# A change to a kernel

A Trainium2 kernel in Tile. Each change is traced through the code before it is run; then its result is given, and at the end why.

## The inputs

From the reference program:

~~~python
D_MODEL = 1024
BATCH = 1
SEQ = 256
DEPTH = 1
N_META = 16
D_MIX = 2 * D_MODEL
SSD_HEAD_DIM = 64
SSD_HEADS = 24
D_SSD = SSD_HEADS * SSD_HEAD_DIM
SSD_GROUPS = 4
SSD_STATE = 128
SSD_CONV = 4
SSD_CHUNK = 128
D_XBC = D_SSD + 2 * SSD_GROUPS * SSD_STATE
D_SC = D_MIX - D_SSD
SC_CONV = 3
D_IN = D_SSD + D_XBC + SSD_HEADS + 3 * D_SC
PEER_HEADS = 8
PEER_KEYS = 128
PEER_EXPERTS = PEER_KEYS * PEER_KEYS
PEER_TOPK = 16
PEER_QDIM = 256
PEER_HALF = PEER_QDIM // 2
PEER_BLOCK = 512
EPS = 1e-6
DEPTH_2 = 2
N_A_LAYERS = DEPTH_2 // 2
N_B_LAYERS = DEPTH_2 - N_A_LAYERS
HG_EXPAND = 128
HG_HEADS = D_MODEL // HG_EXPAND
HG_DV = D_MODEL // HG_HEADS
HG_CHUNK = 32
ATT_HEAD_DIM = 64
ATT_Q_HEADS = D_MODEL // ATT_HEAD_DIM
ATT_KV_HEADS = 2
ATT_GROUP = ATT_Q_HEADS // ATT_KV_HEADS
WINDOW = 128
D_FF = 2816
CONV_WIDTH = 3
F32 = jnp.float32
_drawn_inputs = setup_inputs
def setup_inputs(seed=0):
    out = dict(first_inputs(seed))
    for name, value in second_inputs(seed + 1).items():
        if name != "x":
            out[name + "_2"] = value
    return out
def setup_inputs(seed=0):
    import zlib
    import numpy as np
    out = dict(_drawn_inputs(seed))
    spreads = {}
    factors = {'hg_norm_2': 3.036,
     'hg_lb_logits_2': 7.027,
     'hg_out_norm_2': 5.064,
     'kv_norm_2': 8.0,
     'attn_norm_2': 8.0,
     'attn_sinks_2': 83.793,
     'ffn_norm_2': 2.838,
     'ffn_conv_b_2': 4.368,
     'final_norm_2': 22.842}
    for name, (base, spread) in spreads.items():
        noise = np.random.default_rng([zlib.crc32(name.encode()), seed]).standard_normal(out[name].shape)
        drawn = base * np.exp(spread * noise) if base else spread * noise
        out[name] = __import__('jax').numpy.asarray(drawn.astype(out[name].dtype))
    for name, factor in factors.items():
        out[name] = (out[name] * factor).astype(out[name].dtype)
    return out
~~~

## The kernel

This version passes the check below. Parts that the changes do not touch are left out, as marked.

~~~python
import numpy as np
from contextlib import ExitStack
import concourse.bass as bass
import concourse.tile as tile
from concourse import mybir
import concourse._compat as _compat
def _quiet(msg, *args, **kwargs):
    pass
_compat.warn_once_per_call_stack = _quiet
_compat.log.warn_once_per_call_stack = _quiet
try:
    bass.log.warn_once_per_call_stack = _quiet
except Exception:
    pass
F = mybir.dt.float32
FR = mybir.dt.float32r
U32 = mybir.dt.uint32
I32 = mybir.dt.int32
AF = mybir.ActivationFunctionType
OP = mybir.AluOpType
AX = mybir.AxisListType
EPS = 1e-6
BIG = 1e30
NFF = 22
T0 = 16
_C = {}
def _consts():
    cols, off = [], 0
    def put(name, arr):
        nonlocal off
        arr = np.asarray(arr, np.float32).reshape(128, -1)
        _C[name] = (off, arr.shape[1])
        cols.append(arr)
        off += arr.shape[1]
# ... lines 35 to 40 stand in the diff
    second = off
    lev = [np.eye(128)]
    for l in range(7):
        s = 1 << l
        same = (i[:, None] // (2 * s)) == (i[None, :] // (2 * s))
        lev.append(same & ((i[:, None] // s) % 2 == 0) & ((i[None, :] // s) % 2 == 1))
    put("lev", np.stack(lev, 1))
    d0 = i[:, None] - i[None, :]
    put("dist0", np.where(d0 >= 0, d0, BIG))
    k = np.arange(256)
    d1 = i[:, None] + 128 - k[None, :]
    put("dist1", np.where((d1 >= 0) & (d1 < 128), d1, BIG))
    return np.ascontiguousarray(np.concatenate(cols, 1)), first, second
# ... lines 54 to 67 left out
def layout(inp):
# ... lines 69 to 80 left out
    for what in MIX:
        if what == "d":
            ch.append(A(wdt, 0))
# ... lines 84 to 107 left out
    for base in (2048, 3072):
        for n in range(2):
            for q in range(4):
                ch.append(Bc(w, base + n * 512, q))
# ... lines 112 to 114 left out
    for l in range(2):
        w = g["ffn_w_up_2"][l]
        ch = []
        for i in range(NFF):
            ch.append(A(w, i * 128))
            ch.append(A(w, 2816 + i * 128))
# ... lines 121 to 130 left out
    def cols(x):
        return x.reshape(-1, 128).T
    pv = np.zeros((128, _po), np.float32)
    def put(n, arr):
        c0, wd = _P[n]
        pv[:, c0:c0 + wd] = arr.reshape(128, wd)
    put("ssd_norm", cols(g["ssd_norm_w"][0]))
    put("hg_out_norm", cols(g["hg_out_norm_2"][0]))
# ... lines 139 to 141 left out
    put("conv_w", reord(g["conv_ssd_w"][0]))
    put("conv_b", reord(g["conv_ssd_b"][0][None]))
    put("sc_w", g["conv_sc_w"][0].reshape(3, 4, 128).transpose(2, 1, 0))
    for l in range(2):
        put(f"fw{l}", g["ffn_conv_w_2"][l].reshape(3, NFF, 128).transpose(2, 1, 0))
        put(f"fb{l}", cols(g["ffn_conv_b_2"][l]))
    put("lb", g["hg_lb_logits_2"].reshape(2, 8, 128).transpose(2, 0, 1))
# ... lines 149 to 160 left out
def build(tc, a, out):
    nc = tc.nc
    top = ExitStack()
    with top:
        const = top.enter_context(tc.tile_pool(name="const", bufs=1))
        wsp = top.enter_context(tc.tile_pool(name="wsp", bufs=3))
        ps = top.enter_context(tc.tile_pool(name="ps", bufs=2, space=bass.MemoryType.PSUM))
        dram = top.enter_context(tc.tile_pool(name="dram", bufs=1, space=bass.MemoryType.DRAM))
        small = top.enter_context(tc.tile_pool(name="small", bufs=2))
        AREA = 146.25
        NB = int(AREA * 1024)
        areap = top.enter_context(tc.tile_pool(name="areap", bufs=1, reuse_waits="tile"))
        ring = areap.ring(NB, name="area")
# ... lines 174 to 177 left out
        def place(off, shape, dtype, name):
# ... lines 179 to 186 left out
            return ring.tile([128] + list(shape[1:]), dtype, name=name)
        class Pool:
            def __init__(self, lo, hi, bufs=1):
                self.off, self.hi, self.bufs, self.tags = int(lo * 1024), int(hi * 1024), bufs, {}
            def tile(self, shape, dtype, name=None, tag=None, bufs=None):
                bufs = bufs or self.bufs
                t = self.tags.get(tag or name)
                if t is None:
                    n = 4
                    for d in shape[1:]:
                        n *= d
                    n = (n + 31) // 32 * 32
                    t = self.tags[tag or name] = [[], 0, shape, dtype]
                    for _ in range(bufs):
                        t[0].append(place(self.off, shape, dtype, name))
                        self.off += n
                    assert self.off <= self.hi, (name, self.off, self.hi)
                slots, i, sh, dt_ = t
                assert sh[1:] == shape[1:] and dt_ == dtype, name
                t[1] = i + 1
                x = slots[i % len(slots)]
                return x[:shape[0]] if shape[0] < 128 else x
        V, S, PE, SP = nc.vector, nc.scalar, nc.tensor, nc.sync
# ... lines 210 to 213 left out
        def tt(o, x, y, op):
            V.tensor_tensor(out=o, in0=x, in1=y, op=op)
        def ts(o, x, s1, s2, op0, op1=None):
            if op1 is None:
                V.tensor_scalar(o, x, s1, None, op0=op0)
            else:
                V.tensor_scalar(o, x, s1, s2, op0=op0, op1=op1)
        def stt(o, x, s, y, op0, op1):
            V.scalar_tensor_tensor(o, x, s, y, op0=op0, op1=op1)
        def act(o, i, f, **kw):
            S.activation(o, i, f, **kw)
        def bcast_rows(ap, off, n):
            return bass.AP(tensor=ap.tensor, offset=ap.offset + off, ap=[[0, 128], [1, n]])
        def load_gain(pool, name):
            t = pool.tile([128, 1024], F, name="gain_" + name, bufs=1)
            SP.dma_start(t, bcast_rows(a["gains"], GAINS.index(name) * 1024, 1024))
            return t
        hr = Pool(56, 64)
        hres = hr.tile([128, 2, 1024], F, name="hres")
        xpp = Pool(0, 32, 2)
# ... lines 234 to 237 left out
        V.memset(ones, 1.0)
        warm = small.tile([128, 1], F, name="warm")
        act(warm, ones[:, :1], AF.Square)
        SP.dma_start(hres[:, 0], a["x"][:128])
        SP.dma_start(grow, a["gains"][:1])
        SP.dma_start(cst[:, :128], a["cst"][:, :128])
        SP.dma_start(hres[:, 1], a["x"][128:])
        SP.dma_start(metat, a["meta"])
        pv = const.tile([128, _po], F, name="pv")
        rows = const.tile([128, 88], F, name="rows")
        def C(n):
            o_, w_ = _C[n]
            return cst[:, o_:o_ + w_] if o_ < _CST1 else cst2[:, o_ - _CST2:o_ - _CST2 + w_]
# ... lines 251 to 256 left out
        ident, iota = C("ident"), C("iota")
# ... lines 258 to 268 left out
        raws, hs, ls, spare = {}, {}, {}, {}
        def pump_dma():
            while st["dma"] < min(len(srcs), st["split"] + RAW):
                t = wsp.tile([128, 1024], F, name="raw", tag="raw", bufs=RAW)
                SP.dma_start(t, srcs[st["dma"]])
                raws[st["dma"]] = t
                st["dma"] += 1
        def pump_split():
# ... lines 277 to 279 left out
            if i in spare:
                h, l = (spare[i].tile([128, 1024], FR, name=f"{n}{i}") for n in ("wh", "wl"))
# ... lines 282 to 284 left out
            r = raws.pop(i)
# ... lines 286 to 290 left out
        def pump():
            while st["split"] < min(len(srcs), st["n"] + SA + 1):
# ... lines 293 to 296 left out
        def take():
            n = st["n"]
            st["n"] += 1
            return hs.pop(n), ls.pop(n)
        posts, sides = [], []
        def post(lag, fn):
            posts.append((st["done"] + lag, fn))
        def run_posts(force=False):
            while True:
# ... lines 306 to 308 left out
                for p in due:
                    posts.remove(p)
                    p[1]()
        def add_side(gen, rate=1.0):
            sides.append([gen, rate, 0.0])
        def step_sides():
            for s in list(sides):
                s[2] += s[1]
                while s[2] > 0.0:
                    try:
                        c = next(s[0])
                    except StopIteration:
                        sides.remove(s)
# ... lines 322 to 327 left out
        def drain():
            run_posts(True)
            while sides:
                step_sides()
                run_posts(True)
        def wait(cond):
            while not cond():
# ... lines 335 to 345 left out
        def mm_b(o, hl, xh, xl, k0, sl, first, last, nk=2):
            h, l = (x.rearrange("p (k c) -> p k c", k=nk) for x in hl)
            for j in range(nk):
                mm(o, xh[:, k0 + j, sl], h[:, j], first and j == 0, False)
                mm(o, xh[:, k0 + j, sl], l[:, j], False, False)
                mm(o, xl[:, k0 + j, sl], h[:, j], False, last and j == nk - 1)
        def wb(outs, xh, xl, k0, c0, first, last):
            hl = wnext()
            for t in range(2):
                mm_b(outs[t], hl, xh, xl, k0, slice(c0 + t * 128, c0 + t * 128 + 128), first, last)
            tick()
        def rstd_of(ssq, n, width, np_=128, eps=EPS):
            h = small.tile([128, 8], F, name="rv", bufs=4)[:np_, :n]
            i = small.tile([128, 8], I32, name="rr", bufs=4)[:np_, :n]
            t = small.tile([128, 8], F, name="rt", bufs=4)[:np_, :n]
            r = i.bitcast(F)
            ts(h, ssq, -0.5 / width, -0.5 * eps, OP.mult, OP.add)
            ts(i, h.bitcast(I32), -0.5, float(0x5F3759DF - (1 << 30) - (1 << 22)), OP.mult, OP.add)
            for _ in range(3):
                if n <= 2:
                    for c in range(n):
                        c = slice(c, c + 1)
                        stt(t[:, c], r[:, c], h[:, c], r[:, c], OP.mult, OP.mult)
                        stt(r[:, c], t[:, c], 1.5, r[:, c], OP.add, OP.mult)
                else:
                    tt(t, r, r, OP.mult)
                    tt(t, t, h, OP.mult)
                    stt(r, t, 1.5, r, OP.add, OP.mult)
# ... lines 374 to 391 left out
        def start_next(h, l, c0, nh, between):
            outs = [bank("acc") for _ in range(nh)]
            hls = [take() for _ in range(nh)]
# ... lines 395 to 402 left out
        def scale_of(s2, r):
            rb = rbp.tile([128, 256], F, name="rb")
            if s2 is not None:
                V.tensor_copy(r, rstd_of(s2, 2, 1024))
            p = bank("sm")
            for b in range(2):
                dg = rbp.tile([128, 128], F, name="dg")
                ts(dg, ident, r[:, b:b + 1], None, OP.mult)
# ... lines 411 to 413 left out
        def out_phase(pool, xh, xl, c0, ks, res, sets, nh, rs=None):
# ... lines 415 to 417 left out
            def A(b, n, p):
                cc = slice(n * 512, n * 512 + 512)
                if rs is None:
                    tt(res[:, b, cc], res[:, b, cc], p, OP.add)
                else:
                    stt(res[:, b, cc], p, rs[:, b:b + 1], res[:, b, cc], OP.mult, OP.add)
# ... lines 424 to 431 left out
            pp0 = [bank("acc") for _ in range(2)]
            pp1 = [bank("acc") for _ in range(2)]
# ... lines 434 to 439 left out
            hls = [take() for _ in range(3)]
            def pe(b):
                for i, hl in enumerate(hls):
                    mm_b(pp1[b], hl, xh, xl, 2 * ks[nq - 3 + i], slice(c0 + b * 128, c0 + b * 128 + 128),
# ... lines 444 to 460 left out
            tt(s2, ssb[:, 0], ssb[:, 1], OP.add)
            return outs, s2
        def last_phase(pool, xh, xl, ks, res, rs, gain):
            ssb = small.tile([128, 2, 2], F, name="ssb")
            nq = len(ks)
            def A(b, n, p):
                cc = slice(n * 512, n * 512 + 512)
                stt(res[:, b, cc], p, rs[:, b:b + 1], res[:, b, cc], OP.mult, OP.add)
                sq = pool.tile([128, 512], F, name="sqs", bufs=1)
                act(sq, res[:, b, cc], AF.Square, accum_out=ssb[:, b, n:n + 1])
            pp0 = [bank("acc") for _ in range(2)]
# ... lines 472 to 481 left out
            pp1 = [bank("acc") for _ in range(2)]
# ... lines 483 to 486 left out
            hls = [take() for _ in range(3)]
            for b in range(2):
                for i, hl in enumerate(hls):
                    mm_b(pp1[b], hl, xh, xl, 2 * ks[nq - 3 + i], slice(b * 128, b * 128 + 128), False, i == 2)
                A(b, 1, pp1[b])
                s1 = small.tile([128, 1], F, name="ss1")
                tt(s1, ssb[:, b, 0:1], ssb[:, b, 1:2], OP.add)
                r = rstd_of(s1, 1, 1024)
                act(zg[b], zg[b], AF.Copy, scale=r)
                stt(zg[b, 1], res[:, b, 512:], r, gain[:, 512:], OP.mult, OP.mult)
                for n in range(2):
                    SP.dma_start(out[b * 128:(b + 1) * 128, n * 512:n * 512 + 512], zg[b, 1] if n else zg[b])
        pump_dma()
        SP.dma_start(cst[:, 128:], a["cst"][:, 128:_CST1])
        SP.dma_start(pv, a["pv"])
        SP.dma_start(rows, bcast_rows(a["rows"], 0, 88))
        m1 = Pool(64, AREA)
        cstm = m1.tile([128, _CST2 - _CST1], F, name="cstm")
        SP.dma_start(cstm, a["cst"][:, _CST1:_CST2])
        tri, ugt = (cstm[:, _C[n][0] - _CST1:_C[n][0] - _CST1 + 128] for n in ("tri", "ugt"))
        gmix = [bank("acc") for _ in range(2)]
# ... lines 508 to 511 left out
        V.memset(ss3, 1.0)
        def first_half(x, r, n, c0, np_=128):
            z = xpp.tile([128, 512], F, name="xz", bufs=6)
            stt(z[:np_], x[:np_, n * 512:n * 512 + 512], r, gmix[n][:np_], OP.mult, OP.mult)
# ... lines 516 to 526 left out
        ppz = [bank("acc") for _ in range(2)]
        hls = [take() for _ in range(3)]
        for t in range(2):
            for i in range(3):
                mm_b(ppz[t], hls[i], xTh, xTl, 2 * i, slice(T0 + t * 128, T0 + t * 128 + 128), i == 0, False)
# ... lines 532 to 534 left out
        mx_ = Pool(0, 32)
        m2 = Pool(32, 56, 2)
# ... lines 537 to 552 left out
        V.memset(btok[:, 0], 0.0)
        V.memset(xw[:, 0], 0.0)
        def dt_side(dtr):
# ... lines 556 to 567 left out
            tt(u, pdt3, R("dt_bias")[:, None, :].to_broadcast([128, 3, 24]), OP.add)
            ts(q, u, -1.0, None, OP.mult)
# ... lines 570 to 572 left out
            ts(q, e, 2.0, None, OP.add)
            V.reciprocal(zz.rearrange("p c h -> p (c h)"), q.rearrange("p c h -> p (c h)"))
            tt(zz, zz, e, OP.mult)
            tt(z2, zz, zz, OP.mult)
            ts(q, z2, 2.0 / 19, 2.0 / 17, OP.mult, OP.add)
            yield
            for n in (15, 13, 11, 9, 7, 5, 3, 1):
                tt(q, q, z2, OP.mult)
                ts(q, q, 2.0 / n, None, OP.add)
# ... lines 582 to 584 left out
            V.memset(dt[:, 0], 0.0)
            stt(dt[:, 1:3], u[:, 1:3], 0.0, q[:, 1:3], OP.max, OP.add)
            stt(dt[:16, 0], u[:16, 0], 0.0, q[:16, 0], OP.max, OP.add)
            stt(aa, dt, -1.0, ea[:, None, :].to_broadcast([128, 3, 24]), OP.mult, OP.mult)
            yield
            pd = bank("sm")
            for c in range(2):
                mm(pd[:, c * 24:c * 24 + 24], tri, aa[:, c + 1], True, True)
                mm(pd[:, 48 + c * 24:72 + c * 24], ugt, aa[:, c], True, True)
            mm(pd[:, 96:120], ones, aa[:, 1], True, True)
            yield
            act(ecs.rearrange("p c h -> p (c h)"), pd[:, :48], AF.Exp)
            act(eds.rearrange("p c h -> p (c h)"), pd[:, 48:96], AF.Exp)
# ... lines 598 to 603 stand in the diff
            bc = lambda t, n=128: t[:n, :, None].to_broadcast([n, 6, 64])
            iB, iC, iX = g, 4 + g, 8 + 3 * g
            yield from wait(lambda: flag["dt"] and flag["x"] >= 5 * g + 4)
            pA = bank("tr")
            PE.transpose(pA[:16, :128], xbc[:, iB, :16], ident)
            PE.transpose(pA[:, 128:256], xbc[:, iB, B0], ident)
            pB = bank("tr")
            for j in range(3):
                PE.transpose(pB[:16, j * 128:(j + 1) * 128], xbc[:, iX + j, :16], ident)
            pC = bank("sm")
            mm(pC[:, :128], xbc[:, iB, B0], xbc[:, iC, B0], True, True)
# ... lines 615 to 619 left out
            tt(cbm[:, :, g], pC[:, :256].rearrange("p (c t) -> p c t", c=2),
               tri[:, None, :].to_broadcast([128, 2, 128]), OP.mult)
            def segm(c):
                r = []
                for hf in range(2):
                    m_ = m2.tile([128, 3, 128], F, name="segm", bufs=4)
# ... lines 626 to 628 left out
                    r.append(m_)
# ... lines 630 to 639 left out
            def segs(ms, tag):
                r = []
                for hf in range(2):
# ... lines 643 to 645 left out
                    r.append(p)
                return r
            pl = segs(ms0, "sm")
            ms1 = segm(1)
            yield
            pl += segs(ms1, "tr")
# ... lines 652 to 655 left out
            for p in pl:
                x = m2.tile([128, 3, 128], F, name="lt", bufs=4)
                act(x, p[:, :384].rearrange("p (h t) -> p h t", h=3), AF.Exp)
                lt.append(x)
            yield
            for i in range(4):
                tt(lt[i], lt[i], cbm[:, i // 2, g][:, None, :].to_broadcast([128, 3, 128]), OP.mult)
# ... lines 663 to 666 left out
            pr0 = m2.tile([128, 384], F, name="pr0", bufs=1)
            pr1 = m2.tile([128, 384], F, name="pr1", bufs=1)
            act(pr0, pS0[:, :384], AF.Copy)
            tt(hv(pr1), hv(pS0[:, :384]), bc(etot[:, hh]), OP.mult)
            tt(pr1, pr1, pS1[:, :384], OP.add)
# ... lines 672 to 684 left out
            for c, py, po in ((0, py0, po0), (1, py1, po1)):
                yt = m2.tile([128, 384], F, name="yt")
                tt(hv(yt), hv(po[:, :384]), bc(ecs[:, c, hh]), OP.mult)
                tt(yt, yt, yy[:, c, cc], OP.add)
                tt(yy[:, c, cc], yt, py[:, :384], OP.add)
                yield
            yield from wait(lambda: flag["z"] >= (384 * g + 383) // 512)
            ssg = small.tile([128, 2], F, name="ssg")
            for c in range(2):
                tt(yy[:, c, cc], yy[:, c, cc], zsil[:, c, cc], OP.mult)
                yt = m2.tile([128, 384], F, name="yt")
# ... lines 696 to 708 left out
            for j in range(3):
# ... lines 710 to 713 left out
                stt(mixl[:, k], p, gn, mixh[:, k].bitcast(F), OP.mult, OP.subtract)
# ... lines 715 to 718 left out
        def xbc_chunk(g, j):
            c = (g, 4 + g, 8 + 3 * g, 9 + 3 * g, 10 + 3 * g)[j]
            pp = bank("acc")[:, :272]
            wa(pp, xTh, xTl, 0, 272)
            def fn():
                t = xbc[:, c]
                act(t, pp, AF.Identity, scale=cw[:, c, 3:4], bias=cb[:, c:c + 1])
                for s in (1, 2, 3):
                    stt(t[:, s:], pp[:, :272 - s], cw[:, c, 3 - s:4 - s], t[:, s:], OP.mult, OP.add)
# ... lines 728 to 733 left out
        def z_chunk():
# ... lines 735 to 737 left out
            if q == 0:
                zc["p"] = [bank("acc") for _ in range(2)]
            pp = zc["p"]
            wb(pp, xTh, xTl, 2 * q, T0, q == 0, q == 3)
            if q == 3:
                def fn():
                    for b in range(2):
                        act(zsil[:, b, n * 512:(n + 1) * 512], pp[b], AF.Silu)
                    flag["z"] = n
                post(1, fn)
        def dt_chunk():
# ... lines 749 to 751 left out
            def fn():
                act(dtr, ptd[:24], AF.Copy)
                add_side(dt_side(dtr))
            post(1, fn)
        def sc_chunks(i):
            pc = bank("acc")[:, :258]
            wa(pc, xTh, xTl, T0 - 2, 258)
            cs_ = m2.tile([128, 258], F, name="sccs")
            post(1, lambda pc=pc, cs_=cs_: act(cs_, pc, AF.Copy))
            px = bank("acc")[:, :258]
            wa(px, xTh, xTl, T0 - 2, 258)
            ac = m2.tile([128, 256], F, name="scac")
            def fn(px=px, cs_=cs_, ac=ac, i=i):
                tt(cs_, px, cs_, OP.mult)
                ts(ac, cs_[:, 2:258], scwt[:, i, 2:3], None, OP.mult)
                stt(ac, cs_[:, 1:257], scwt[:, i, 1:2], ac, OP.mult, OP.add)
                stt(ac, cs_[:, 0:256], scwt[:, i, 0:1], ac, OP.mult, OP.add)
            post(1, fn)
            pb = bank("acc")[:, :256]
            wa(pb, xTh, xTl, T0, 256)
            def fn(pb=pb, ac=ac, i=i):
                tt(ac, pb, ac, OP.mult)
# ... lines 774 to 779 stand in the diff
            if what == "d":
                dt_chunk()
            elif what == "Z":
                for _ in range(4):
                    z_chunk()
            elif what == "S":
                sc_chunks(si)
                si += 1
            else:
                for j in range(5):
                    xbc_chunk(int(what), j)
                add_side(ssd_group(int(what)))
        drain()
        xq = Pool(64, 80)
        xqh = xq.tile([128, 8, 256], FR, name="xqh")
        xql = xq.tile([128, 8, 256], FR, name="xql")
        nzp = Pool(32, 56)
        gffn = load_gain(nzp, "g_ffn")
        heads, s2 = out_phase(nzp, mixh, mixl, 0, (6, 7, 0, 1, 2, 3, 4, 5), hres, [(gffn, xqh, xql, 0)], 3)
        hsp = dram.tile([128, 2, 1024], F, name="hsp")
        SP.dma_start(hsp, hres)
        tp = Pool(128, AREA)
        gp = tp
        HA = 96
        ha, hb0, hb1 = Pool(0, 96), Pool(96, 112), Pool(112, 128)
        hparts = {}
        def Hact(j0, j1, t0, t1):
            r = []
            if j0 < min(j1, HA) and t0 < t1:
                if 0 not in hparts:
                    hparts[0] = ha.tile([128, HA, 256], F, name="hactA")
                je = min(j1, HA)
                r.append((slice(0, je - j0), slice(0, t1 - t0), hparts[0][:, j0:je, t0:t1]))
            lo = max(j0, HA)
            for i, p in ((1, hb0), (2, hb1)):
                ts_, te = max(t0, (i - 1) * 128), min(t1, i * 128)
                if lo < j1 and ts_ < te:
                    if i not in hparts:
                        hparts[i] = p.tile([128, 128 - HA, 128], F, name=f"hactB{i}")
                    r.append((slice(lo - j0, j1 - j0), slice(ts_ - t0, te - t0),
                              hparts[i][:, lo - HA:j1 - HA, ts_ - (i - 1) * 128:te - (i - 1) * 128]))
            return r
# ... lines 822 to 829 stand in the diff
        def q_post(c, pp, qs, extra=0):
            def f1():
                act(qs[:, 128:384], pp, AF.Copy)
            def f2():
                p = bank("sm")[:, :256].rearrange("p (b k) -> p b k", b=2)
                for b in range(2):
                    mm(p[:, b], qs[:, 128 + b * 128:256 + b * 128], qs[:, :128], True, True)
                def f3():
                    for b in range(2):
                        act(score(b, c), p[:, b], AF.Copy, scale=rq[:, b:b + 1])
                    ust["sc"].add(c)
# ... lines 841 to 843 left out
        def top16(vals, idxs, src, w, part):
            if part == 0:
                V.max(out=vals[:, 0:8], in_=src)
                V.max_index(out=idxs[:, 0:8], in_max=vals[:, 0:8], in_values=src)
                V.match_replace(out=w, in_to_replace=vals[:, 0:8], in_values=src, imm_value=-3.0e38)
            else:
                V.max(out=vals[:, 8:16], in_=w)
                V.max_index(out=idxs[:, 8:16], in_max=vals[:, 8:16], in_values=w)
        def topk1(tb):
            for c in range(16):
                yield from wait(lambda: c in ust["sc"])
                w = gp.tile([128, 128], F, name="sw", bufs=1)
                for part in range(2):
                    top16(vh[:, c], ih[:, c], score(tb, c), w, part)
                    yield 0.4 if part else 0.6
            ust["topk"] = tb
        def topk2(tb):
            V.tensor_copy(ihf, ih)
            vr = vh.rearrange("p (h s) r -> p h s r", s=2)
            ir = ihf.rearrange("p (h s) r -> p h s r", s=2)
            best = tp.tile([128, 8, 16], F, name="best")
            pos = tp.tile([128, 8, 16], U32, name="pos")
            cd = gp.tile([128, 8, 64], F, name="cdw", bufs=1)
            for r, n, c0, nr in ((0, 16, 0, 1), (1, 8, 16, 1), (2, 5, 24, 1), (3, 4, 29, 1), (4, 3, 33, 1),
                                 (5, 2, 36, 3), (8, 1, 42, 8)):
                shp = [128, 8, nr, n]
                tt(cd[:, :, c0:c0 + nr * n].rearrange("p h (r s) -> p h r s", r=nr),
                   vr[:, :, 0, r:r + nr, None].to_broadcast(shp),
                   vr[:, :, 1, None, :n].to_broadcast(shp), OP.add)
            yield 1.2
            for h in range(8):
                w = gp.tile([128, 128], F, name="sw", bufs=1)
# ... lines 876 to 882 stand in the diff
            pf = vh.rearrange("p (s h) r -> p s h r", s=2)
            V.tensor_copy(place_f, pos)
            ts(pf[:, 0], place_f, -41.0, 0.0, OP.add, OP.max)
            ts(pf[:, 1], place_f, -42.0, 0.0, OP.add, OP.max)
            tt(pf[:, 1], place_f, pf[:, 1], OP.subtract)
            for c0, n in ((16, 16), (24, 8), (29, 5), (33, 4), (36, 3), (38, 2), (40, 2), (42, 2)):
                if c0 < 42:
                    stt(pf[:, 0], place_f, float(c0), pf[:, 0], OP.is_ge, OP.add)
                ts(step_f, place_f, float(c0), float(n), OP.is_ge, OP.mult)
                tt(pf[:, 1], pf[:, 1], step_f, OP.subtract)
                yield 0.5
            yield
            gs_ = tp.tile([128, 8], F, name="gs_")
            V.tensor_reduce(out=gs_, in_=gt, op=OP.add, axis=AX.X)
            V.reciprocal(gs_, gs_)
            tt(gt, gt, gs_[:, :, None].to_broadcast([128, 8, 16]), OP.mult)
            yield
            isel = ih.bitcast(F).rearrange("p (s h) r -> p s h r", s=2)
            for s in range(2):
                for h2 in range(4):
                    eq = gp.tile([128, 8, 64], F, name="cdw", bufs=1)
                    eq = eq.rearrange("p h c -> p (h c)").rearrange("p (h k r) -> p h k r", h=2, k=16)
                    hh = slice(2 * h2, 2 * h2 + 2)
                    tt(eq, iota[:, None, None, :16].to_broadcast([128, 2, 16, 16]),
                       pf[:, s, hh, :, None].to_broadcast([128, 2, 16, 16]), OP.is_equal)
                    yield 0.6
                    tt(eq, eq, ir[:, hh, s, None, :].to_broadcast([128, 2, 16, 16]), OP.mult)
# ... lines 910 to 921 stand in the diff
                if pm is not None:
                    q4, pg = pm
                    J = ust["J"]
                    tsl = (q4 * 4, q4 * 4 + 4)
                    for jj, _, hv_ in Hact(0, J, *tsl):
                        hv_ = hv_.rearrange("p j t -> p t j")
                        tt(hv_, pg[:, :, jj], hv_, OP.mult)
                    ust["T"] = q4 * 4 + 4
                    late = (pg, J, tsl)
                    pm = None
                else:
                    late = None
                if ab is not None:
                    q4, A_, B_ = ab
                    pg = bank("sm").rearrange("p (t j) -> p t j", t=4)
                    for j in range(4):
                        mm(pg[:, j], A_[:, j], B_[:, j], True, True)
                    pm = (q4, pg)
                    ab = None
                if t4 < tb * 32 + 32:
                    oA = gp.tile([128, 4, 128], F, name="oA", bufs=2)
# ... lines 943 to 948 stand in the diff
                    ab = (t4, oA, oB)
                if late is not None and late[1] < 128:
                    pg, J, tsl = late
# ... lines 952 to 977 stand in the diff
            SP.dma_start(qs[:, :128], a["sk"][c])
            return qs
        rq = rstd_of(s2, 2, 1024)
        def u_norm():
            for b in range(2):
                for n in range(2):
                    cc = slice(n * 512, n * 512 + 512)
                    z = nzp.tile([128, 512], F, name="xz", bufs=4)
                    stt(z, hres[:, b, cc], rq[:, b:b + 1], gffn[:, cc], OP.mult, OP.mult)
                    tr_half(z, n, xTh, xTl, T0 + b * 128)
                    yield
        add_side(u_norm())
        add_side(peer_side())
        for c in range(16):
            qs = sk_load(c)
            if c < 3:
                q_post(c, heads[c][:, :256], qs, c)
                if c == 2:
                    run_posts()
            else:
                pp = bank("acc")[:, :256]
                wa(pp, xqh, xql, 0, 256)
                q_post(c, pp, qs)
# ... lines 1001 to 1014 stand in the diff
            if j2 == 46:
                while ust["topk"] < 1:
                    step_sides()
            pp = bank("acc").rearrange("p (j t) -> p j t", j=2)
            for j in range(2):
                wa(pp[:, j], xTh, xTl, T0, 256)
# ... lines 1021 to 1032 stand in the diff
            wts[j2] = (wth, wtl)
        def v_mm(j, hl, t, ns=(0, 1)):
            h, l = hl
            wth, wtl = (x[:, j % 2, t * 128:t * 128 + 128] for x in wts[j // 2])
            for n in ns:
                c_ = slice(n * 512, n * 512 + 512)
                mm(pacc[t * 2 + n], wth, h[:, c_], j == 0, False)
                mm(pacc[t * 2 + n], wth, l[:, c_], False, False)
            for n in ns:
                c_ = slice(n * 512, n * 512 + 512)
                mm(pacc[t * 2 + n], wtl, h[:, c_], False, j == 127)
        b2 = Pool(0, 62)
        gn = {}
        w_split(0)
        for j in range(125):
            if j == 97:
# ... lines 1049 to 1051 left out
                SP.dma_start(hold, hsp)
                SP.dma_start(cst2, a["cst"][:, _CST2:])
# ... lines 1054 to 1067 left out
        hls = [take() for _ in range(3)]
        nzp = Pool(50, 62)
        rbp = Pool(60, 62.25)
        ssv = small.tile([128, 2, 2, 2], F, name="ssv")
        zs = {}
        def v_A(b, n):
            cc = slice(n * 512, n * 512 + 512)
            tt(hold[:, b, cc], hold[:, b, cc], pacc[b * 2 + n], OP.add)
# ... lines 1076 to 1079 left out
        def v_C(b, n):
            cc = slice(n * 512, n * 512 + 512)
# ... lines 1082 to 1110 left out
        tt(s12, ssv[:, :, 0], ssv[:, :, 1], OP.add)
        e1 = small.tile([128, 2], F, name="e1")
        ts(e1, s12[:, 0], EPS, 1024 * EPS * EPS, OP.mult, OP.add)
        tt(e1, e1, s12[:, 1], OP.add)
        rh = small.tile([128, 2], F, name="rh")
        V.tensor_copy(rh, rstd_of(e1, 2, 1024, eps=0.0))
# ... lines 1117 to 1121 left out
        lev = C("lev").rearrange("p (l t) -> p l t", l=8)
        hg = Pool(62.25, AREA)
# ... lines 1124 to 1130 left out
        tt(lbe, lbl, lbm[:, None, :].to_broadcast([128, 2, 8]), OP.subtract)
        act(lbe, lbe, AF.Exp)
        tt(lbm, lbe[:, 0], lbe[:, 1], OP.add)
        V.reciprocal(lbm, lbm)
        tt(lb, lbe[:, 0], lbm, OP.mult)
        ts(lb1, lb, -1.0, 1.0, OP.mult, OP.add)
# ... lines 1137 to 1141 left out
        HQ, HK, HF, HC, HX = {}, {}, {}, {}, {}
# ... lines 1143 to 1146 left out
        SC2 = [[hg.tile([128, 4, 128], F, name=f"sc{hb}{b}") for b in range(2)] for hb in range(2)]
        SCALE = 128.0 ** -0.5
        hf = {"q": -1, "v": -1, "g": -1, "o": -1}
        def f_post(h, pp):
            hb, hi = divmod(h, 4)
            def f1():
                tt(HF[hb][:, hi], pp, rb, OP.mult)
                act(HF[hb][:, hi], HF[hb][:, hi], AF.Sigmoid)
            def f2():
                ts(HF[hb][:, hi], HF[hb][:, hi], lb1[:, h:h + 1], lb[:, h:h + 1], OP.mult, OP.add)
            post(1, f1)
            post(2, f2)
        def q_post2(h, pp):
            hb, hi = divmod(h, 4)
            def f1():
                tt(HC[hb][:, hi], pp, rb, OP.mult)
# ... lines 1163 to 1165 left out
        def lev_pe(key, qry):
            r = []
            for b in range(2):
# ... lines 1169 to 1172 left out
                r.append(p.rearrange("p (h t) -> p h t", h=4))
            return r
        def lev_put(hb, l, pr):
            m_ = lev[:, l][:, None, :].to_broadcast([128, 4, 128])
            for b in range(2):
                if l == 0:
                    tt(SC2[hb][b], pr[b], m_, OP.mult)
                else:
                    V.copy_predicated(SC2[hb][b], m_.bitcast(U32), pr[b])
        def hg_batch(hb):
            yield from wait(lambda: hf["q"] >= 4 * hb + 3)
            ts(HK[hb], HF[hb], -1.0, 1.0, OP.mult, OP.add)
            ts(HC[hb], HC[hb], SCALE, None, OP.mult)
# ... lines 1186 to 1190 left out
            T = fl(HF[hb])
            for l in range(7):
# ... lines 1193 to 1197 left out
                Tv = T.rearrange("p (m two) -> p m two", two=2)
                qv = fl(HQ[hb]).rearrange("p (m two s) -> p m two s", two=2, s=s)
                kv = fl(HK[hb]).rearrange("p (m two s) -> p m two s", two=2, s=s)
                tt(qv[:, :, 1], qv[:, :, 1], Tv[:, :, 0, None].to_broadcast([128, m, s]), OP.mult)
                tt(kv[:, :, 0], kv[:, :, 0], Tv[:, :, 1, None].to_broadcast([128, m, s]), OP.mult)
                if l < 6:
                    Tn = hg2.tile([128, 512], F, name="hT", bufs=2)[:, :m]
                    tt(Tn, Tv[:, :, 0], Tv[:, :, 1], OP.mult)
                    T = Tn
# ... lines 1207 to 1213 left out
        def hg_outs(hb):
            yield from wait(lambda: hf["v"] >= hb)
            po = []
            for b in range(2):
                p = bank("sm")
                for i in range(4):
                    vs = slice((hb * 4 + i) * 128, (hb * 4 + i + 1) * 128)
# ... lines 1221 to 1224 left out
                po.append(p)
            yield
            ss8 = small.tile([128, 2, 4], F, name="ss8")
            cc = slice(hb * 512, (hb + 1) * 512)
# ... lines 1229 to 1234 left out
            for b in range(2):
                tt(h4(oo[:, b, cc]), h4(po[b]), r[:, b, :, None].to_broadcast([128, 4, 128]), OP.mult)
            yield
            yield from wait(lambda: hf["g"] >= hb)
            for b in range(2):
                tt(oo[:, b, cc], oo[:, b, cc], gsil[:, b, cc], OP.mult)
            for k2 in (2 * hb, 2 * hb + 1):
# ... lines 1242 to 1249 left out
                stt(ol[:, 2 * k2:2 * k2 + 2], p, gn, hh.bitcast(F), OP.mult, OP.subtract)
        def hg_side():
            yield from hg_batch(0)
            yield from hg_batch(1)
            yield from hg_outs(0)
            yield from hg_outs(1)
        add_side(hg_side(), 1.15)
        for i in range(16):
            if i < 3:
                pp = heads[i][:, :256]
            else:
                pp = bank("acc")[:, :256]
                wa(pp, xTh, xTl, T0, 256)
            (q_post2 if i % 8 >= 4 else f_post)(4 * (i // 8) + i % 4, pp)
            if i == 2:
                run_posts()
        for key, dst, fn in (("v", vt, AF.Copy), ("g", gsil, AF.Silu)):
            for n in range(2):
                pp = [bank("acc") for _ in range(2)]
                for q in range(4):
                    wb(pp, xTh, xTl, 2 * q, T0, q == 0, q == 3)
                def f1(key=key, dst=dst, fn=fn, n=n, pp=pp):
                    for b in range(2):
                        act(dst[:, b, n * 512:(n + 1) * 512], pp[b], fn, scale=rh[:, b:b + 1])
# ... lines 1274 to 1277 left out
        def ffn(l, heads, rb):
            f1 = Pool(62.25, 112.25)
# ... lines 1280 to 1283 left out
            def gate_post(i, pg, cv):
                def p1_():
# ... lines 1286 to 1288 left out
                    for s in (1, 2):
                        stt(cv[:, s:], gs_[:, :256 - s], fw[:, i, 2 - s:3 - s], cv[:, s:], OP.mult, OP.add)
# ... lines 1291 to 1298 left out
            for i in range(NFF):
                cv = f1.tile([128, 256], F, name="cv", bufs=4)
                for j in range(2):
                    c = 2 * i + j
                    if c < 3:
                        pp = heads[c][:, :256]
                    else:
                        pp = bank("acc")[:, :256]
                        wa(pp, xTh, xTl, T0, 256)
                    (val_post if j else gate_post)(i, pp, cv)
# ... lines 1309 to 1314 left out
        kvp = Pool(112.25, 128.25)
        kvh = kvp.tile([128, 8, 256], FR, name="kvh")
        kvl = kvp.tile([128, 8, 256], FR, name="kvl")
        heads, s2 = out_phase(Pool(128.25, AREA), fh, fl_, 0, tuple(range(NFF // 2)), hres,
# ... lines 1319 to 1321 left out
        at = Pool(62.25, 116)
        at2 = Pool(132, AREA, 2)
# ... lines 1324 to 1331 left out
        def attn_pair(i, qT):
            slope = [2.0 ** (-8.0 * (i + 1) / 16), 2.0 ** (-8.0 * (8 + i + 1) / 16)]
            sc = at.tile([128, 2, 384], F, name="asc", bufs=3)
            pss = []
            for s in range(2):
                pr = slice(s * 64, s * 64 + 64)
# ... lines 1338 to 1340 left out
                pss.append(p)
            yield
            for s in range(2):
                sl = float(-np.float32(slope[s]))
                stt(sc[:, s], dist, sl, pss[s][:, :384], OP.mult, OP.add)
            sk = R("sinks")[:, i:i + 9:8]
            mx = at2.tile([128, 2, 2], F, name="amx")
            V.tensor_reduce(out=mx[:, :, 0], in_=sc[:, :, :128], op=OP.max, axis=AX.X)
            V.tensor_reduce(out=mx[:, :, 1], in_=sc[:, :, 128:], op=OP.max, axis=AX.X)
            skb = sk[:, :, None].to_broadcast([128, 2, 2])
# ... lines 1351 to 1354 left out
            ts(nm, mx, -1.0, None, OP.mult)
            act(es, es, AF.Exp)
            dn = at2.tile([128, 2, 2], F, name="adn")
            for s in range(2):
                act(sc[:, s, :128], sc[:, s, :128], AF.Exp, bias=nm[:, s, 0:1], accum_out=dn[:, s, 0:1])
                act(sc[:, s, 128:], sc[:, s, 128:], AF.Exp, bias=nm[:, s, 1:2], accum_out=dn[:, s, 1:2])
            yield
            tt(dn, dn, es, OP.add)
            V.reciprocal(dn.rearrange("p a b -> p (a b)"), dn.rearrange("p a b -> p (a b)"))
            for s in range(2):
                ts(sc[:, s, :128], sc[:, s, :128], dn[:, s, 0:1], None, OP.mult)
                ts(sc[:, s, 128:], sc[:, s, 128:], dn[:, s, 1:2], None, OP.mult)
            pts = []
            for s in range(2):
                p = bank("tr")
                for j in range(3):
                    PE.transpose(p[:, j * 128:(j + 1) * 128], sc[:, s, j * 128:(j + 1) * 128], ident)
                pts.append(p)
# ... lines 1373 to 1377 left out
            for s in range(2):
                vs = slice(s * 64, s * 64 + 64)
# ... lines 1380 to 1388 left out
        def attn_side():
            for i in range(8):
                yield from wait(lambda: i in qTs)
                yield from attn_pair(i, qTs.pop(i))
        def v_side():
# ... lines 1394 to 1397 left out
            for b in range(2):
                ts(vtok[:, b], p[:, b * 128:(b + 1) * 128], ra[:, b:b + 1], None, OP.mult)
        add_side(v_side())
        add_side(attn_side(), 3.0)
        for i in range(8):
            pq = bank("acc")[:, :256]
            wa(pq, xTh, xTl, T0, 256)
            def f1(i=i, pq=pq):
                qT = at.tile([128, 256], F, name="aq", bufs=8)
                stt(qT, pq, 0.125, rb, OP.mult, OP.mult)
# ... lines 1408 to 1410 left out
        nzp = Pool(50, 60)
# ... lines 1412 to 1415 left out
        spare[len(srcs) - 2] = spare[len(srcs) - 1] = Pool(112.5, 132)
        last_phase(Pool(132, AREA), fh, fl_, tuple(range(NFF // 2)), hres, rf, gn["final_norm"])
def kernel(**inputs):
    import concourse.bacc as _bacc
    from concourse.bass_utils import run_bass_kernel_spmd as _run
# ... lines 1421 to 1431 left out
~~~

## The check

Each version is built for the chip and then run in the instruction-level simulator with its race detector on. The run must end, and the outputs must be finite and agree with the reference within bounds. A version can fail by a data race, a semaphore race, a deadlock, NaN or inf, wrong values, a read of memory that it has not written, or a refusal by the build. The simulator fills memory that was never written with NaN and refuses most reads of bytes that still belong to an earlier tile. Tile gives a tile its slot at its first write; tiles of one tag take their slots in the order in which the code first writes them, while other ready work may be reordered; a deadlock over slots is found when the kernel is built.

## Change 1, to the kernel above

~~~diff
--- before.py
+++ after.py
@@ -35,6 +35,7 @@
     i = np.arange(128)
     put("ident", np.eye(128))
     put("iota", np.broadcast_to(i[None, :], (128, 128)))
+    put("row", i[:, None])
     first = off
     put("tri", i[:, None] <= i[None, :])
     put("ugt", i[:, None] > i[None, :])
@@ -598,6 +599,15 @@
             act(etot, pd[:, 96:120], AF.Exp)
             flag["dt"] = True
         B0, B1 = slice(T0, T0 + 128), slice(T0 + 128, T0 + 256)
+        gtab = dram.tile([128 * 128 * 128, 1], F, name="gtab")
+        gtv = gtab.rearrange("(a c) o -> a (c o)", a=128)
+        zero = m2.tile([128, 256], F, name="zero", bufs=1)
+        V.memset(zero, 0.0)
+        def zero_side():
+            for i in range(16):
+                yield
+                SP.dma_start(gtv[:, i * 1024:(i + 1) * 1024].rearrange("a (k c) -> a k c", k=4),
+                             zero[:, None, :].to_broadcast([128, 4, 256]))
         def ssd_group(g):
             cc = slice(g * 384, (g + 1) * 384)
             hh = slice(6 * g, 6 * g + 6)
@@ -774,6 +784,7 @@
                 act(mixh[:, 12 + i], ac, AF.Copy)
             post(1, fn)
             post(2, lambda ac=ac, i=i: tt(mixl[:, 12 + i], ac, mixh[:, 12 + i].bitcast(F), OP.subtract))
+        add_side(zero_side(), 0.5)
         z_chunk()
         si = 0
         for what in MIX[1:]:
@@ -822,8 +833,10 @@
         vh = tp.tile([128, 16, 16], F, name="vh")
         ih = tp.tile([128, 16, 16], U32, name="ih")
         ihf = tp.tile([128, 16, 16], F, name="ihf")
-        idxT = tp.tile([128, 3, 256], F, name="idxT")
-        ust = {"J": 0, "T": 0, "sc": set(), "topk": -1}
+        idxT = tp.tile([128, 3, 128], F, name="idxT")
+        gplace = tp.tile([128, 128], I32, name="gplace")
+        gval = tp.tile([128, 8, 16], F, name="gval")
+        ust = {"J": 0, "T": 128, "sc": set(), "topk": -1}
         scores = Pool(112, 128).tile([128, 32, 128], F, name="scores")
         def score(tb, c):
             return scores[:, tb * 16 + c]
@@ -876,7 +889,7 @@
                 for part in range(2):
                     top16(best[:, h], pos[:, h], cd[:, h, :50], w[:, :50], part)
                 yield 0.7
-            gt = tp.tile([128, 8, 16], F, name="gt")
+            gt = gval if tb == 0 else tp.tile([128, 8, 16], F, name="gt")
             tt(gt, best, best[:, :, 0:1].to_broadcast([128, 8, 16]), OP.subtract)
             act(gt, gt, AF.Exp)
             place_f, step_f = best, pos.bitcast(F)
@@ -910,12 +923,36 @@
                     yield 0.6
                     V.tensor_reduce(out=isel[:, s, hh], in_=eq, op=OP.add, axis=AX.X, negate=(s == 0))
                     yield 0.6
+            if tb == 0:
+                pl = ihf.rearrange("p (s h) r -> p s (h r)", s=2)[:, 0]
+                flat = lambda t: t.rearrange("p h r -> p (h r)")
+                ts(pl, flat(isel[:, 0]), -16384.0, C("row"), OP.mult, OP.add)
+                stt(gplace, flat(isel[:, 1]), 128.0, pl, OP.mult, OP.add)
+                scatter()
+                return
             pt = bank("tr")
             for j, src in enumerate((isel[:, 0], isel[:, 1], gt)):
                 PE.transpose(pt[:, j * 128:(j + 1) * 128], src.rearrange("p h r -> p (h r)"), ident)
             yield
-            V.tensor_copy(idxT[:, :, tb * 128:(tb + 1) * 128],
-                          pt[:, :384].rearrange("p (j t) -> p j t", j=3))
+            V.tensor_copy(idxT, pt[:, :384].rearrange("p (j t) -> p j t", j=3))
+        last = []
+        def after(ins, others):
+            for other in others:
+                tc.add_manual_dep(ins.ins, other.ins.name, mybir.DependencyInfo(
+                    mybir.DependencyClass.Sync, mybir.DependencyReason.DATA), reason="the same places")
+        def scatter():
+            for h in range(8):
+                before, head = list(last), []
+                for r in range(16):
+                    c = slice(h * 16 + r, h * 16 + r + 1)
+                    ins = nc.gpsimd.indirect_dma_start(
+                        out=gtab, out_offset=bass.IndirectOffsetOnAxis(ap=gplace[:, c].bitcast(U32), axis=0),
+                        in_=gval[:, h, r:r + 1], in_offset=None, compute_op=OP.add)
+                    for other in head:
+                        tc.declare_no_dep(ins.ins, other.ins, reason="other places")
+                    after(ins, before)
+                    head.append(ins)
+                last[:] = head
         def g_side(tb):
             ab, pm = None, None
             for t4 in range(tb * 32, tb * 32 + 34):
@@ -943,6 +980,7 @@
                     oB = gp.tile([128, 4, 128], F, name="oB", bufs=2)
                     for j in range(4):
                         t = t4 * 4 + j
+                        t -= tb * 128
                         act(oA[:, j], iota, AF.Square, bias=idxT[:, 0, t:t + 1])
                         ts(oB[:, j], iota, idxT[:, 1, t:t + 1], idxT[:, 2, t:t + 1], OP.is_equal, OP.mult)
                     act(oA, oA, AF.Relu, scale=-1.0, bias=ones[:, 0:1])
@@ -952,26 +990,15 @@
                     for jj, _, hv_ in Hact(J, 128, *tsl):
                         act(hv_.rearrange("p j t -> p t j"), pg[:, :, J + jj.start:J + jj.stop], AF.Copy)
                 yield 1.2 + 0.004 * ust["J"]
-        def alternate(g1, g2):
-            gens = [g1, g2]
-            while gens:
-                for g in list(gens):
-                    try:
-                        c = next(g)
-                        yield c
-                    except StopIteration:
-                        gens.remove(g)
         def paced(gen, rate):
             for c in gen:
                 yield (1.0 if c is None else c) / rate
         def peer_side():
             yield from paced(topk1(0), 1.3)
             yield from paced(topk2(0), 1.3)
-            def second():
-                yield from topk1(1)
-                yield from topk2(1)
-            yield from paced(alternate(g_side(0), second()), 1.4)
-            yield from paced(g_side(1), 1.6)
+            yield from paced(topk1(1), 1.1)
+            yield from paced(topk2(1), 1.1)
+            yield from paced(g_side(1), 1.25)
         skp = Pool(0, 16, 8)
         def sk_load(c):
             qs = skp.tile([128, 384], F, name="qs")
@@ -1001,14 +1028,15 @@
         def u_post(j2, pp):
             def f1():
                 T = ust["T"]
-                if T > 0:
-                    act(pp[:, :, :T], pp[:, :, :T], AF.Gelu)
+                if T > 128:
+                    act(pp[:, :, 128:T], pp[:, :, 128:T], AF.Gelu)
                     def f2():
-                        for _, tsl, hv_ in Hact(2 * j2, 2 * j2 + 2, 0, T):
-                            tt(hv_, pp[:, :, tsl], hv_, OP.mult)
+                        for _, tsl, hv_ in Hact(2 * j2, 2 * j2 + 2, 128, T):
+                            tt(hv_, pp[:, :, 128 + tsl.start:128 + tsl.stop], hv_, OP.mult)
                     post(1, f2)
-                for _, tsl, hv_ in Hact(2 * j2, 2 * j2 + 2, T, 256):
-                    act(hv_, pp[:, :, T + tsl.start:T + tsl.stop], AF.Gelu)
+                for t0, t1 in ((0, 256),) if T == 128 else ((0, 128), (T, 256)):
+                    for _, tsl, hv_ in Hact(2 * j2, 2 * j2 + 2, t0, t1):
+                        act(hv_, pp[:, :, t0 + tsl.start:t0 + tsl.stop], AF.Gelu)
                 ust["J"] = 2 * j2 + 2
             post(1, f1)
         for j2 in range(64):
@@ -1021,12 +1049,24 @@
             u_post(j2, pp)
         drain()
         wp = Pool(128, 136, 2)
-        spare[333] = Pool(136, AREA)
+        spare[333] = Pool(136, 144)
+        gtp = Pool(144, AREA, 2)
+        gts = {}
+        def g_load(j2):
+            gts[j2] = gtp.tile([128, 2, 128], F, name="gts")
+            after(SP.dma_start(gts[j2].rearrange("p j t -> p (j t)"), gtv[:, j2 * 256:(j2 + 1) * 256]), last)
+        g_load(0)
+        g_load(1)
         pacc = [bank("acc") for _ in range(4)]
         wts = {}
         def w_split(j2):
             wth = wp.tile([128, 2, 256], FR, name="wth")
             wtl = wp.tile([128, 2, 256], FR, name="wtl")
+            g = gts.pop(j2)
+            for _, tsl, hv_ in Hact(2 * j2, 2 * j2 + 2, 0, 128):
+                tt(hv_, hv_, g, OP.mult)
+            if j2 + 2 < 64:
+                g_load(j2 + 2)
             for _, tsl, hv_ in Hact(2 * j2, 2 * j2 + 2, 0, 256):
                 act(wth[:, :, tsl], hv_, AF.Copy)
                 tt(wtl[:, :, tsl], hv_, wth[:, :, tsl].bitcast(F), OP.subtract)
~~~

### Trace

1. Hunks in order.
- `_consts`: adds `row` [128,1] before `first`.
- After `B0, B1`: DRAM tile `gtab` of 128·128·128 floats, view `gtv` [128,16384], SBUF `zero` [128,256] in `m2`, `zero_side` with 16 SP DMAs.
- `add_side(zero_side(), 0.5)` before `z_chunk()`.
- `tp`: `idxT` shrinks to [128,3,128]; new `gplace` I32 [128,128] and `gval` [128,8,16]; `ust["T"]` starts at 128.
- `gt` is `gval` for `tb == 0`.
- `topk2(0)`: computes `gplace`, calls `scatter()` (128 accumulating indirect DMAs on GpSimd) and returns; `topk2(1)` fills `idxT`.
- `g_side`: `t -= tb * 128`.
- `alternate` removed; the order is topk1(0), topk2(0), topk1(1), topk2(1), g_side(1).
- `u_post`: tokens 0..128 always take a plain Gelu.
- `spare[333]` shrinks to 136–144 KiB; `gtp` takes 144–146.25; `g_load` and a multiply in `w_split`.

2. Constants. `row` comes before `first`, so `C("row")` falls in `cst`, loaded by `cst[:, 128:]` from `a["cst"][:, 128:_CST1]`. The allocation of `cst` and the definition of `_CST1` are left out. `tri` and `ugt` are addressed relative to `_CST1`, so they move together with it.

3. Zeroing. Trip i writes columns i·1024 to (i+1)·1024; trip 15 ends at 16384, so the whole table is covered and each element is named once. The source repeats through a step of 0, which the Trainium skill, "DMA: Bandwidth & Descriptors", allows for a source. `V.memset(zero, 0.0)` precedes the reads, and `drain()` finishes the generator before `scatter()` is traced. `zero` adds 1024 bytes to `m2` (24576 bytes). Printed tiles: segm 6144, lt 6144, pr0 and pr1 3072, yt 3072, sccs 2·1056, scac 2048, total 22592; with `zero` 23616. That leaves 960 bytes. Any further `m2` tiles would stand in left-out lines, so the printed sum fits.

4. `tp` space, 128–146.25 KiB = 18688 bytes. Before: vh, ih, ihf 3072, idxT 3072, sw 512, best 512, pos 512, cdw 2048, gt 512, gs_ 32, oA 4096, oB 4096 = 18464. After: idxT 1536, plus gplace 512 and gval 512, with gt kept for tb 1: 17952. The total drops by 512.

5. Index. `isel[:, 0]` is written with `negate=(s == 0)`, so it holds −i0, and −i0·(−16384) + p gives i0·16384 + p. Adding i1·128 gives at most 127·16384 + 127·128 + 127 = 2097151, the last element of `gtab` and below 2^24, so fp32 is exact. In `gtv`, row is i0 and column is i1·128 + t. Does that match the old layout? `mm(pg[:, j], A_[:, j], B_[:, j])` puts the `oA` index (i0) on partitions and the `oB` index (i1) on the free axis, which is the `j` of `Hact`. `g_load(j2)` reads columns j2·256 to +256, that is i1 = 2·j2, 2·j2+1 by t 0..127; j2 = 63 ends at 16384. The layouts agree.

6. Does `pl` destroy live data? `pl` is the first 128 floats of `ihf`. The last read of `ir` is in the `eq` loop, which ends before `pl` is written, and `topk2(1)` rewrites `ihf` from `ih`. `isel` aliases `ih`; `topk1(1)` overwrites it only afterwards on VectorE, under Tile's tracking. `gplace` and `gval` are written only for tb 0, so the 128 DMAs keep stable sources. `gval` is normalised by `tt(gt, gt, gs_...)` before `scatter()`.

7. Scatter hazards. The same skill page requires GpSimd for indirect and accumulating DMAs, unique indices within one DMA, and a wait between accumulates on the same bytes.
- Within one DMA, partition p contributes + p, so the 128 indices differ.
- Within a head, the 16 picks are distinct positions of `cd`, hence distinct (i0, i1) pairs. `declare_no_dep` there matches the data, barring exact ties in top16.
- Across heads the same expert may recur. For h = 1, `before` holds all 16 DMAs of h = 0 and `after(ins, before)` adds Sync edges. For h = 7 the chain reaches back through completions to h = 0.
- Argument direction: the dependent instruction comes first, the earlier one by name.

8. Zeroing against the scatter. Head 0's DMAs write `gtab` after the 16 zero DMAs. `declare_no_dep` names only scatter-to-scatter pairs. r = 0 gets a tracked dependency on the zero writes, since `gtab` is a pool tile. If the tracker kept only the last writer, r = 1..15 would lose theirs; they are then likely, though by no edge, still issued on GpSimd after r = 0's wait on the zero completions has passed. The order likely holds in both cases.

9. Table reads. `after(SP.dma_start(...), last)` makes each load wait for all 16 DMAs of head 7, and through step 7 for all others. `last` is filled by then, because `drain()` precedes `g_load(0)`. `gtp` holds 2304 bytes and needs 2·1024. Slots: load 0 takes slot 0, load 1 slot 1. `w_split(0)` multiplies by slot 0 and then traces `g_load(2)` into slot 0, a tracked write after read. The last load is `g_load(63)` from j2 = 61. The remaining `w_split` calls are left out; in ascending order each `pop` finds its key. `spare[333]` needs wh and wl, 2·4096 = 8192 bytes, exactly 136–144 KiB.

10. Do the new `gts` bytes evict a live `tp` tile? 144 KiB is offset 16384 in `tp`, among late tiles such as `oA`/`oB`, all dead after `drain()`. `gplace` and `gval` lie at offsets 4608–5632, under `wp`, whose ring placement waits for earlier readers.

11. `u_post` and `Hact`.
- T = 128: one range (0,256); for j ≥ 96 both `hactB` parts are written with t0 + tsl offsets of 0..128 and 128..256.
- T = 132: Gelu in place on 128:132, `f2` multiplies with `128 + tsl`, plain Gelu on (0,128) and (132,256).
- T = 256: the range (256,256) returns an empty list.
- `g_side(1)`: t4 = 32 gives t = 0..3, t4 = 63 gives 124..127, and T becomes q4·4 + 4 = 132 first.
- In `w_split`, `Hact(.., 0, 128)` yields one [128,2,128] view, the shape of `g`; HA = 96 is even, so no pair straddles.

12. `hactB2` shares 112–128 KiB with `scores`. Is it placed while scores are still read? It is first requested by `g_side(1)` or at j2 = 48. `g_side(1)` follows `topk1(1)`, and `if j2 == 46: while ust["topk"] < 1` closes the other path. `hactB1` at 96–112 is first placed at j2 = 48, later than before. The removed `alternate` held no wait. The early return skips a `bank("tr")` and adds no slot demand.

13. Forecast. No fault follows from the printed lines. The riskiest access is the unordered group of 16 accumulating scatters per head into `gtab`, closed by the distinct places of step 7, by `after(ins, before)` across heads and by `after(..., last)` for the loads. The residual risks, in order, are a race report on the indirect writes, a builder refusal of the indirect form, and the 960 bytes of margin in `m2`. The version is expected to pass.

Verdict before the run: it passes the check (chance of passing: 66 in 100).

### Result

The version passed the check. It also gave the right result on a Trainium2 chip.

## Why change 1 passed

A near version failed with a data race:

~~~text
RaceCondition: Single-core race (core 0)
READ(gtab_275) without proper synchronization with prior op WRITE(gtab_275) that updates DMASW7_49 to 128, but this READ only waited on DMASW7_49 >= 112. Both are SDMA packets (numbered per (queue, engine) ring, over the whole run, in the order their producers registered them): prior is packet #63 on SWDGE queue 0 (qPoolDynamic) engine 13; current is packet #66 on SWDGE queue 0 (qPoolDynamic) engine 13: same ring (engine 13), but no packet from #63 up to (not including) #66 carries DMB, and a bit on the later packet itself orders nothing before it. Remedy: DMB on the earlier packet (or one bet [cut]
[cut]
~~~

From that version to this one:

~~~diff
--- before.py
+++ after.py
@@ -936,7 +936,12 @@
             yield
             V.tensor_copy(idxT, pt[:, :384].rearrange("p (j t) -> p j t", j=3))
+        last = []
+        def after(ins, others):
+            for other in others:
+                tc.add_manual_dep(ins.ins, other.ins.name, mybir.DependencyInfo(
+                    mybir.DependencyClass.Sync, mybir.DependencyReason.DATA), reason="the same places")
         def scatter():
             for h in range(8):
-                head = []
+                before, head = list(last), []
                 for r in range(16):
                     c = slice(h * 16 + r, h * 16 + r + 1)
@@ -946,5 +951,7 @@
                     for other in head:
                         tc.declare_no_dep(ins.ins, other.ins, reason="other places")
+                    after(ins, before)
                     head.append(ins)
+                last[:] = head
         def g_side(tb):
             ab, pm = None, None
@@ -1048,5 +1055,5 @@
         def g_load(j2):
             gts[j2] = gtp.tile([128, 2, 128], F, name="gts")
-            SP.dma_start(gts[j2].rearrange("p j t -> p (j t)"), gtv[:, j2 * 256:(j2 + 1) * 256])
+            after(SP.dma_start(gts[j2].rearrange("p j t -> p (j t)"), gtv[:, j2 * 256:(j2 + 1) * 256]), last)
         g_load(0)
         g_load(1)
~~~

The weakest place is `gtab`, which receives 128 accumulating indirect DMAs. The Trainium skill, "DMA: Bandwidth & Descriptors", states the rule: an accumulate reads its destination and writes it later, the same engine or queue does not order a DMA that reads what an earlier DMA wrote, and the dependent DMA must wait for the earlier one's completion semaphore.

Within a head the 16 scatters go to distinct places, so `tc.declare_no_dep(..., reason="other places")` leaves them unordered. Across heads an expert can recur, so each scatter must wait for all 16 of the previous head. `after(ins, before)` with `last[:] = head` adds these edges, and `after(SP.dma_start(...), last)` makes every `g_load` wait for all of head 7.

The near version had the same `declare_no_dep` but none of the `after` lines. Its message shows `READ(gtab_275)` waiting on `DMASW7_49 >= 112`, while an earlier write raises that semaphore to 128, one increment of 16 more. Both are packets on the GpSimd queue, #63 and #66 on engine 13, and in the printed code only the scatters reach `gtab` from that queue, so the pair is two scatters, the read being the accumulate's own. The repair adds edges between scatters only from one head to the next, and it removed the report, so the two belong to different heads. Automatic tracking therefore did not cover the whole previous head. The message names a DMB bit as a remedy; the skill page leaves barrier bits to the descriptor generators and gives the semaphore wait, which this code uses. The edge on `g_load` alone was not run.

The trace in hindsight. Step 7 decided it: `before` holds all 16 DMAs of the previous head and `after(ins, before)` adds Sync edges; step 9 extended this to the loads. Step 8 rested on a guess about what the tracker keeps and on issue order on GpSimd. Steps 2, 3, 9 and 10 leaned on left-out lines: the allocation of `cst`, further `m2` tiles, the remaining `w_split` calls and the body of `place`. The result settles the three doubts of step 13: no race was reported on the indirect writes, the build accepted the indirect form, and `zero` fitted in `m2`. Exact ties in `top16` were not run as a case.

To carry over. Where accumulating indirect DMAs into one DRAM table are released from each other with `declare_no_dep`, check that every DMA of the next group that can reach the same places, and every later load of the table, waits for the completion of all DMAs of the previous group, here through an explicit Sync edge to each. Sharing the GpSimd queue or a DMA engine does not order them.
